# A change to a kernel

A Trainium2 kernel in raw Bass. Each change is traced through the code before it is run; then its result is given, and at the end why.

## The inputs

From the reference program:

~~~python
D_MODEL = 1024
BATCH = 1
SEQ = 512
DEPTH = 1
CHUNK = 64
Q_BLOCK = 2 * CHUNK
MIX_WIDTH = D_MODEL
POOL_WIDTH = MIX_WIDTH // 2
POOL_WINDOWS = (2, 4, 8, 16)
POOL_GROUP = POOL_WIDTH // len(POOL_WINDOWS)
ATTN_WIDTH = MIX_WIDTH - POOL_WIDTH
ATTN_HEADS = 8
HEAD_DIM = ATTN_WIDTH // ATTN_HEADS
IN_WIDTH = POOL_WIDTH + 3 * ATTN_WIDTH + ATTN_HEADS
PEER_HEADS = 8
PEER_KEYS = 128
PEER_EXPERTS = PEER_KEYS * PEER_KEYS
PEER_QUERY = 256
PEER_TOPK = 16
PEER_TOKEN_BLOCK = 128
EPS = 1e-6
kernel_name = "hybrid_pool_fox_peer_block"
_drawn_inputs = setup_inputs
def setup_inputs(seed: int = 0) -> dict:
    key = jax.random.key(seed)
    ks = jax.random.split(key, 16)
    f32 = jnp.float32
    nrm = lambda k, shape, s: jax.random.normal(k, shape, f32) * s
    return {
        "x": jax.random.normal(ks[0], (BATCH, SEQ, D_MODEL), f32),
        "norm1_g": 1.0 + nrm(ks[1], (DEPTH, D_MODEL), 0.02),
        "w_in": nrm(ks[2], (DEPTH, D_MODEL, IN_WIDTH), D_MODEL ** -0.5),
        "b_forget": jax.random.uniform(ks[3], (DEPTH, ATTN_HEADS), f32, 1.0, 4.0),
        "q_norm_g": 1.0 + nrm(ks[4], (DEPTH, ATTN_HEADS, HEAD_DIM), 0.02),
        "k_norm_g": 1.0 + nrm(ks[5], (DEPTH, ATTN_HEADS, HEAD_DIM), 0.02),
        "w_pool": nrm(ks[6], (DEPTH, len(POOL_WINDOWS), POOL_GROUP, POOL_GROUP), POOL_GROUP ** -0.5),
        "pool_scale": 1.0 + nrm(ks[7], (DEPTH, POOL_WIDTH), 0.02),
        "w_out": nrm(ks[8], (DEPTH, MIX_WIDTH, D_MODEL), MIX_WIDTH ** -0.5),
        "norm2_g": 1.0 + nrm(ks[9], (DEPTH, D_MODEL), 0.02),
        "w_query": nrm(ks[10], (DEPTH, D_MODEL, PEER_HEADS * PEER_QUERY), D_MODEL ** -0.5),
        "peer_sub_keys": nrm(ks[11], (DEPTH, 2, PEER_KEYS, PEER_QUERY // 2), (PEER_QUERY // 2) ** -0.5),
        "expert_u": nrm(ks[12], (DEPTH, PEER_EXPERTS, D_MODEL), D_MODEL ** -0.5),
        "expert_v": nrm(ks[13], (DEPTH, PEER_EXPERTS, D_MODEL), PEER_HEADS ** -0.5),
    }
def setup_inputs(seed=0):
    import zlib
    import numpy as np
    out = dict(_drawn_inputs(seed))
    spreads = {}
    factors = {'q_norm_g': 17.762, 'k_norm_g': 17.301, 'pool_scale': 8.341, 'norm2_g': 12.949}
    for name, (base, spread) in spreads.items():
        noise = np.random.default_rng([zlib.crc32(name.encode()), seed]).standard_normal(out[name].shape)
        drawn = base * np.exp(spread * noise) if base else spread * noise
        out[name] = __import__('jax').numpy.asarray(drawn.astype(out[name].dtype))
    for name, factor in factors.items():
        out[name] = (out[name] * factor).astype(out[name].dtype)
    return out
~~~

## The kernel

This version passes the check below. Parts that the changes do not touch are left out, as marked.

~~~python
import concourse.bass as bass
from concourse import mybir
from contextlib import ExitStack
F32 = mybir.dt.float32
F32R = mybir.dt.float32r
U32 = mybir.dt.uint32
BF16 = mybir.dt.bfloat16
ALU = mybir.AluOpType
ACT = mybir.ActivationFunctionType
AX = mybir.AxisListType
P = 128
T = 512
D = 1024
KD = D // P
TB = T // P
HEADS, DH = 8, 64
WINDOWS = (2, 4, 8, 16)
PH = 8
TOPK = 16
NKEY = 128
NCH = 128
PAD = 16
EPS = 1e-6
LOWEST = -3.0e38
VALUES = (0, 1, 2, 3)
F_W, F_LOW = 4, 32
QK_W = tuple(range(5, 13))
POOL_W, OUT_W, EARLY_W = 13, 17, 25
UP_EARLY = 4
NQ = 2 * PH
QUERY_W = EARLY_W + UP_EARLY
UP_W = QUERY_W + NQ
V_W = UP_W + NCH - UP_EARLY
END_W = V_W + NCH
RAW, SPLIT = 3, 4
FIRST = P
DT = T - FIRST
DB = DT // P
ROWS = 8
PICKS = PH * TOPK
FEW = 32
AT = DT - FEW
DOTS = FEW + PICKS
GROUP = 4
GROUPS = DT // GROUP
HALF = 64
HALVES = DT // HALF
KEPT = 2
SENT = HALVES - KEPT
HALF_GROUPS = HALF // GROUP
QUAD = 4
QUADS = NCH // QUAD
LOADS = 3
VRAW = 7
UNITS = ((3, 0), (0, 0), (3, 1), (0, 1), (1, 0), (1, 1), (2, 0), (2, 1))
DOTS_OF = {(3, 1): (2, 1, 2, 1), (0, 1): (2, 3, 2, 3), (1, 0): (2, 2, 2, 2), (1, 1): (2, 2, 2, 2),
           (2, 0): (2, 2, 3, 3), (2, 1): (3, 2, 3, 2)}
UPS_RETR, UPS_SOFT, UPS_GATE = 60, 6, 48
UP_SOFT = UP_EARLY + UPS_RETR
UP_GATE = UP_SOFT + UPS_SOFT
UP_REST = UP_GATE + UPS_GATE
CHUNK_GROUPS = GROUPS // UPS_GATE
TAIL_W = UP_W + UP_REST - UP_EARLY
UPS_FEW = 36
MOVE_QUERY, MOVE_UP, FEW_GELU = 11, 8, 40
ROWS_AT, ROWS_AGAIN = (-1, 4, 12), 41
DOTS_RETR = FEW + 20
DOTS_WAIT, DOTS_SOFT = 5, 11
DOTS_GATE = DOTS_RETR + DOTS_SOFT
GATE_DOTS, GATE_ROWS = 86, 86
DOTS_LATE = 6
SPLITS_ON_POOL = True
PIECES = 8
LINE = 512
LEFT_EDGE = 2176
C_ID, C_MASK, C_IOTA, C_BLOCK, C_ONES, C_CNT = 0, 128, 256, 384, 512, 640
N_CONST = 704
G1, G2, QG, KG, PS, BF = 0, 8, 16, 20, 24, 28
N_VEC = 128
def program(nc, xvT, wst, consts, w_pool, keysT, uT, u, v, out):
    g_dram = nc.dram_tensor("gates_dram", (SENT, P, NCH, HALF), F32, kind="Internal").ap()
    a_dram = nc.dram_tensor("a_dram", (NCH // 2, P, 2, AT), F32, kind="Internal").ap()
    f_dram = nc.dram_tensor("forget_dram", (HEADS, T), F32, kind="Internal").ap()
    v_rows = v.rearrange("c p n -> (c p) n")
    xT = xvT[:, N_VEC:].rearrange("p (k t) -> p k t", t=T)
    ctx = ExitStack()
    with ctx:
        def sb(name, shape, dt=F32, where=ctx, side=None):
            return where.enter_context(nc.sbuf_tensor(name, shape, dt, side=side))
        def sem(name):
            return ctx.enter_context(nc.semaphore(name))
        cst = sb("cst", [P, N_CONST])
        sb("to_line", [P, (-LEFT_EDGE // 4 - N_CONST) % (LINE // 4)])
        keys = sb("keys", [P, 2, NKEY])
        identr = sb("identr", [P, P], F32R)
        edge = ExitStack()
        edges = sb("edges", [P, 120], F32, edge, "right")
        rmin = edges[:, 0:2 * TB].rearrange("p (b o) -> p b o", o=2)
        rsum = edges[:, 2 * TB:4 * TB].rearrange("p (b o) -> p b o", o=2)
        dense = ExitStack()
        xv = sb("xv", [P, N_VEC + KD * T], F32, dense, "right")
        vec, x = xv[:, 0:N_VEC], xv[:, N_VEC:].rearrange("p (k t) -> p k t", t=T)
        hh = sb("hh", [P, KD, T], F32R, dense, "right")
        hl = sb("hl", [P, KD, T], F32R, dense, "right")
        dense.close()
        late = ExitStack()
        xraw = sb("xraw", [P, VRAW - RAW, D], F32, late, "right")
        gt = [sb(f"gt{i}", [P, SENT, QUAD * HALF], F32, late, "right") for i in (1, 2)]
        wf = [sb(f"wf{i}", [P, QUAD, AT], F32, late, "right") for i in (1, 2)]
        Wh = [sb("Wh1", [P, QUAD, DT], F32R, late, "right")]
        Wl = [sb("Wl1", [P, QUAD, DT], F32R, late, "right")]
        raw = sb("raw", [P, RAW, D])
        wh = sb("wh", [P, SPLIT, D], F32R)
# ... lines 114 to 145 left out
        few.close()
        picked = sb("picked", [P, ROWS, D], where=ups)
        picks = sb("picks", [P, PICKS], U32, ups)
        pick_a = sb("pick_a", [P, PICKS], where=ups)
# ... lines 150 to 154 left out
        gates.close()
        gt.insert(0, sb("gt0", [P, SENT, QUAD * HALF], where=ups))
        wf.insert(0, sb("wf0", [P, QUAD, AT], where=ups))
        Wh.insert(0, sb("Wh0", [P, QUAD, DT], F32R, ups))
        Wl.insert(0, sb("Wl0", [P, QUAD, DT], F32R, ups))
        ups.close()
        retr = ExitStack()
        sc = sb("sc", [P, NQ, TB, NKEY], where=retr)
        qh = sb("qh", [P, 2, T], where=retr)
        sc2 = sb("sc2", [P, 4, NKEY], where=retr)
        kv = sb("kv", [P, 8, TOPK], where=retr)
        ku = sb("ku", [P, 8, TOPK], U32, where=retr)
        cand = sb("cand", [P, 4, TOPK, TOPK], where=retr)
        cand2 = sb("cand2", [P, 4, TOPK * TOPK], where=retr)
        pos = sb("pos", [P, 4, TOPK], U32, where=retr)
        ab = sb("ab", [P, 2, 4, TOPK], U32, where=retr)
        hit = sb("hit", [P, 2, 4, TOPK, TOPK], where=retr)
        best = sb("best", [P, TB, PH, TOPK], where=retr)
        ge = sb("ge", [P, TB, PH, TOPK], where=retr)
        gs = sb("gs", [P, TB, PH], where=retr)
        gr = sb("gr", [P, TB, PH], where=retr)
        listed = sb("listed", [P, PICKS], U32, retr)
        moved = sb("moved", [P, FEW], U32, retr)
        few_a = sb("few_a", [P, 2, FEW], where=retr)
        retr.close()
        y = gbuf[:, 0, :, :].rearrange("p c t -> p (c t)")
        low = [ctx.enter_context(nc.psum_tensor(f"bank{i}", [P, T], F32)) for i in range(6)]
        wide = ctx.enter_context(nc.psum_tensor("wide", [P, 2 * T], F32))
        bank = low + [wide[:, 0:T], wide[:, T:2 * T]]
        H_BANKS = (0, 3)
        GP = 2
        SS, PV = 2, 3
        S_BANK, PT_BANK = 4, 6
        GATE_BANK, IOTA_BANK = 4, 5
        LIST_BANK = 2
# ... lines 190 to 232 left out
        picks_ready, rows_t_ready = sem("picks_ready"), sem("rows_t_ready")
        row_in = [sem(f"row_in{i}") for i in range(ROWS)]
        dots_done, pick_gelu, pick_ready = sem("dots_done"), sem("pick_gelu"), sem("pick_ready")
        first_init, first_added = sem("first_init"), sem("first_added")
        x_free = sem("x_free")
        gt_in = [sem(f"gt_in{i}") for i in range(LOADS)]
        at_in = [sem(f"at_in{i}") for i in range(LOADS)]
        wf_ready, W_hi, W_lo = sem("wf_ready"), sem("W_hi"), sem("W_lo")
        v_lo = sem("v_lo")
# ... lines 242 to 244 left out
        FREE_BANKS = 2
        BLOCKS = {1: (0, 1), 2: (2,), 3: (3,)}
        PIECES_OF = {1: ((0, 0), (0, 1), (1, 1)), 2: ((0, 2), (1, 2), (2, 2)), 3: ((0, 3), (1, 3), (2, 3), (3, 3))}
# ... lines 248 to 262 left out
        def sums(i):
            return [(5, "ss", i), (6, "norm", i)]
        stages = [("norm1", 0, [])] + [("proj", n, []) for n in VALUES]
        stages += [("proj", F_W, []), ("columns", 0, []), ("proj", QK_W[0], []), ("proj", QK_W[1], sums(0))]
        stages += [("proj", QK_W[2], sums(1)), ("proj", QK_W[3], [(3, "parts", 2)])]
        stages += pair(0, QK_W[4]) + pair(1, QK_W[6]) + pair(2, POOL_W) + pair(3, POOL_W + 2)
        stages += [("begin", OUT_W, []), ("turn", (3, 3), []), ("mean", 3, [])]
        stages += [("begin", OUT_W + 1, []), ("poolmix", 2, []), ("pv", 3, [])]
        stages += [("proj", OUT_W, [(7, "poolmix", 3)])] + [("proj", OUT_W + m, []) for m in range(1, KD)]
        stages += [("norm2", 0, []), ("early", 0, [])]
        in_turn = [s for what, i, inner in stages for s in [(w, j) for _, w, j in inner] + [(what, i)]]
        def kind(n):
            return ("f" if n == F_W else "v" if n in VALUES else "qk" if n in QK_W else "pool" if n < OUT_W
                    else "out")
        def z_of(n):
            return QK_W.index(n) if n in QK_W else n - POOL_W + len(QK_W)
        def bank_of(n):
            return n % 2
        def taken(n):
            return {"f": (f_taken, 1), "out": (x1_ready, n - OUT_W + 1)}.get(kind(n)) or (zc_ready, z_of(n) + 1)
        BEGUN, LEFT = (4, 5, 6), (0, 1, 7, 2, 3)
        SQ_QK, SQ_OUT = KD, 2 * KD
        POOL_HI = tuple(range(QK_W[4] + 3, OUT_W + 3)) if SPLITS_ON_POOL else ()
        def made_hi(n):
            return n + 1 - sum(m <= n for m in POOL_HI)
        def block_of(c, b, o):
            return 2 * TB * c + 2 * b + o
        def turned(c, r, o):
            return 6 * c + 2 * (r - 1) + o + 1
        def saved(c, r, o):
            return 8 * c + (2 * (o + 1) if r == 1 else 2 * r + o + 1)
        def a_of(j):
            return act_a[:, (j // 2) % 2, j % 2, :]
        def done_up(j):
            return j - UP_EARLY + NQ + 1
        def by_dve(n):
            return (n - V_W) % QUAD == QUAD - 1 if n >= V_W else n >= TAIL_W and (n - TAIL_W) % 2 == 1
        def low_done(n):
            return v_lo if by_dve(n) else w_lo, sum(by_dve(m) == by_dve(n) for m in range(n + 1))
        def raw_of(n):
            s = (n - V_W) % VRAW
            return raw[:, n % RAW, :] if n < V_W else raw[:, (V_W + s) % RAW, :] if s < RAW else xraw[:, s - RAW, :]
        def landed(n):
            c = n - V_W
            return (raw_in[n % RAW], 16 * (n // RAW + 1)) if n < V_W else (v_in[c % VRAW], 16 * (c // VRAW + 1))
        def rows_after(n):
            c, gate, rest = n - UP_W, UP_GATE - UP_EARLY, UP_REST - UP_EARLY
            first = FEW + ROWS + gate - ROWS_AGAIN
            tail = DOTS - first - GATE_ROWS
            def beside(j):
                if j < ROWS:
                    return ROWS_AT[0] + j // 2
                if j < FEW // 2:
                    return ROWS_AT[1] + j - ROWS
                if j < FEW + ROWS:
                    return ROWS_AT[2] + j - FEW // 2
                return ROWS_AGAIN + j - FEW - ROWS
            retr = [j for j in range(first) if c == beside(j)]
            gates = [first + i for i in range(GATE_ROWS) if c == gate + i * UPS_GATE // GATE_ROWS]
            last = [first + GATE_ROWS + i for i in range(tail) if c == rest + i * (NCH - UP_REST - 1) // tail]
            downs = [DOTS + i for i in range(PICKS) if n == (V_W + i - 2 if i >= ROWS else V_W - 2 + i // 2)]
            return retr + gates + last + downs
        def row_in_x(k):
            return (in_x[k // 2] if k else in_row), 16
        def few_gates(q):
            return gbuf[:, KEPT - 1, QUAD * q:QUAD * q + QUAD, HALF - FEW:HALF]
        block = ctx.enter_context(nc.Block())
        @block.sync
        def _(sp):
            def load_x(i):
                sp.dma_start(x[:, 2 * i:2 * i + 2, :], xT[:, 2 * i:2 * i + 2, :]).then_inc(in_x[i], 16)
            def load_first():
                sp.dma_start(raw[:, 0, 0:T], wst[0][:, 0:T]).then_inc(in_half, 16)
                sp.dma_start(xv[:, 0:N_VEC + T], xvT[:, 0:N_VEC + T]).then_inc(in_row, 16)
                sp.dma_start(raw[:, 0, T:], wst[0][:, T:]).then_inc(raw_in[0], 16)
                sp.dma_start(x[:, 1, :], xT[:, 1, :]).then_inc(in_x[0], 16)
                load_x(1)
            def load_quad(q):
                s, chunks = q % LOADS, slice(QUAD * q, QUAD * q + QUAD)
                if q == 0:
                    sp.wait_ge(oh_used, GROUPS)
                    for half in range(2):
                        sp.wait_ge(gp_stored[half], 16 * PIECES * (SENT // 2))
                elif q < LOADS:
                    sp.wait_ge(w_used, V_W)
                else:
                    sp.wait_ge(W_lo, 2 * (q - LOADS + 1))
                sp.dma_start(gt[s][:, :, :], g_dram[:, :, chunks, :].rearrange("h p c t -> p h (c t)"))\
                  .then_inc(gt_in[s], 16)
                for j in range(2):
                    sp.wait_ge(a_out[j], 16 * (q + 1))
                sp.dma_start(wf[s][:, :, :].rearrange("p (g c) t -> p g (c t)", g=2),
                             a_dram[2 * q:2 * q + 2].rearrange("g p c t -> p g (c t)")).then_inc(at_in[s], 16)
            def weights(n):
                if n < EARLY_W:
                    return wst[n]
                if n < QUERY_W:
                    return uT[n - EARLY_W]
                if n < UP_W:
                    return wst[EARLY_W + n - QUERY_W]
                return uT[UP_EARLY + n - UP_W] if n < V_W else v[n - V_W]
            load_first()
            for n in range(1, END_W):
                if n == 4:
                    sp.dma_start(wp[:, :, :], w_pool).then_inc(in_pool, 16)
                    sp.dma_start(keys[:, :, :], keysT).then_inc(in_keys, 16)
                c = n - V_W
                for q in range(QUADS):
                    if c == (-4, 3, 5)[q] if q < LOADS else c == QUAD * q - 6:
                        load_quad(q)
                if RAW <= c < VRAW:
                    sp.wait_ge(x_free, 1)
                elif c >= VRAW:
                    sp.wait_ge(*low_done(n - VRAW))
                elif n >= RAW:
                    sp.wait_ge(*low_done(n - RAW))
                sp.dma_start(raw_of(n), weights(n)).then_inc(landed(n)[0], 16)
                if n in (1, 2):
                    load_x(n + 1)
                if n == 2:
                    sp.dma_start(cst[:, :], consts).then_inc(in_consts, 16)
            sp.wait_ge(dve_copied, 1)
            sp.dma_start(out[0], y[:, 0:D]).then_inc(stored, 16)
            for b in range(DB - 1):
                sp.wait_ge(dve_copied, b + 2)
                sp.wait_ge(act_copied, b + 1)
                sp.dma_start(out[1 + b], y[:, (1 + b) * D:(2 + b) * D]).then_inc(stored, 16)
            sp.wait_ge(dve_copied, DB + 1)
            sp.dma_start(out[DB][:, 0:T], y[:, DB * D:DB * D + T]).then_inc(stored, 16)
            sp.wait_ge(act_copied, DB)
            sp.dma_start(out[DB][:, T:D], y[:, DB * D + T:(DB + 1) * D]).then_inc(stored, 16)
            sp.wait_ge(stored, 16 * (TB + 1))
        @block.gpsimd
        def _(pool):
            for n in range(END_W):
                if n == 0:
                    pool.wait_ge(half_hi, 1)
                    pool.tensor_tensor(wl[:, 0, 0:T], raw[:, 0, 0:T], wh[:, 0, 0:T].bitcast(F32), ALU.subtract)\
                        .then_inc(half_lo, 1)
                    pool.wait_ge(half_lo, 1)
                    pool.wait_ge(early_lo, 1)
                    pool.sem_inc(w_lo, 1)
                elif n == 1:
                    pool.wait_ge(early_lo, 3)
                    pool.sem_inc(w_lo, 1)
                elif n == F_W:
                    of_raw, of_hi, of_lo = (a[:, s, :].rearrange("p (k m) -> p k m", k=KD)
                                            for a, s in ((raw, n % RAW), (wh, n % SPLIT), (wl, n % SPLIT)))
                    heads = slice(F_LOW, F_LOW + HEADS)
                    pool.wait_ge(w_hi, made_hi(n))
                    pool.tensor_copy(of_lo[:, :, 0:HEADS], of_hi[:, :, heads].bitcast(F32)).then_inc(f_split, 1)
                    pool.wait_ge(f_split, 1)
                    pool.tensor_tensor(of_lo[:, :, heads], of_raw[:, :, heads], of_hi[:, :, heads].bitcast(F32),
                                       ALU.subtract).then_inc(w_lo, 1)
                elif not by_dve(n):
# ... lines 418 to 431 left out
                for j in rows_after(n):
                    if j in (0, FEW // 2):
                        pool.wait_ge(moved_in, 16 * (P // FEW) * (1 if j == 0 else 2))
                        pool.wait_ge(rows_t_ready, 1)
                    elif j == FEW:
                        pool.wait_ge(picks_ready, 1)
                    if j >= DOTS + ROWS:
                        pool.wait_ge(first_added, j - DOTS - ROWS + 1)
                    elif j >= ROWS:
                        pool.wait_ge(dots_done, j - ROWS + 1)
                    at = moved[:, j:j + 1] if j < FEW else picks[:, (j - FEW) % PICKS:(j - FEW) % PICKS + 1]
                    pool.indirect_dma_start(out=picked[:, j % ROWS, :], out_offset=None, in_=u if j < DOTS else v_rows,
                                            in_offset=bass.IndirectOffsetOnAxis(ap=at, axis=0))\
                        .then_inc(row_in[j % ROWS], 16)
        @block.scalar
        def _(act):
            split = 0
            def hi_to(last):
                nonlocal split
                while split <= min(last, END_W - 1):
                    n, split = split, split + 1
                    if n in POOL_HI:
                        continue
                    act.wait_ge(*landed(n))
                    if n >= SPLIT:
                        act.wait_ge(w_used, n - SPLIT + 1)
                    part = slice(T, D) if n < 2 else slice(0, D)
                    act.activation(wh[:, n % SPLIT, part], raw_of(n)[:, part], ACT.Copy).then_inc(w_hi, 1)
            def square(i, src):
                if i >= 3:
                    act.wait_ge(sq_used, i - 2)
                act.activation(sq[:, i % 3, :], src, ACT.Square).then_inc(sq_ready, 1)
            def forget(h):
                act.dma_start(nf[:, h % 2, :], f_dram[h:h + 1, :].broadcast_to([P, T])).then_inc(nf_in[h % 2], 16)
            act.preload_act_table_set("natural_log_exp_and_others")
            roots = 0
            for what, i in in_turn:
                if what == "norm1":
# ... lines 470 to 475 left out
                    for k in range(KD):
# ... lines 477 to 479 left out
                        if k == 2:
                            act.wait_ge(*landed(1))
                            act.activation(wh[:, 1, 0:T], raw[:, 1, 0:T], ACT.Copy).then_inc(half_hi, 1)
                            hi_to(1)
                        square(k, x[:, k, :])
                        if k in (0, 3, 5):
                            hi_to((k + 1) // 2)
                elif what == "proj":
                    n = i
                    if n >= 2 and kind(n) != "qk":
                        hi_to(n + 3)
                    if kind(n) == "f":
                        act.wait_ge(w_used, F_W + 1)
# ... lines 493 to 501 left out
                    elif kind(n) in ("qk", "pool"):
# ... lines 503 to 511 left out
                        if kind(n) == "qk":
                            hi_to(n + 3)
                        if n == QK_W[0]:
                            act.wait_ge(f_done, 1)
# ... lines 516 to 566 left out
                if what == "norm1":
                    hi_to(SPLIT)
                if what in ("norm1", "ss", "norm2"):
                    act.wait_ge(var_ready, roots + 1)
# ... lines 571 to 576 left out
                if what == "norm1":
                    hi_to(SPLIT + 1)
                if what == "norm2":
                    for k in range(KD):
# ... lines 581 to 583 left out
                        if k in (0, 3, 6):
                            hi_to(EARLY_W + 3 + k // 3)
                        act.activation(hh[:, k, :], bank[H_BANKS[k % 2]][:, :], ACT.Copy).then_inc(h_hi, 1)
                if what == "early":
                    for j in range(UP_EARLY):
                        act.wait_ge(early_scaled, j + 1)
                        act.activation(a_of(j), bank[S_BANK + j][:, 0:AT], ACT.Gelu).then_inc(early_done, 1)
                        hi_to(EARLY_W + j + SPLIT)
                        if j % 2:
                            act.wait_ge(early_done, j + 1)
# ... lines 594 to 598 left out
            for whole, part in ((hh, few_h), (hl, few_l)):
                act.activation(part.rearrange("p k (q t) -> p k q t", t=FEW),
                               whole[:, :, T - FEW:T].bitcast(F32).unsqueeze(2).broadcast_to([P, KD, P // FEW, FEW]),
                               ACT.Copy).then_inc(few_copied, 1)
            def save_scores(k):
                act.wait_ge(sc_prod, k + 1)
                act.activation(sc[:, k, :, :].rearrange("p b k -> p (b k)"), bank[S_BANK + k % 2][:, :], ACT.Copy)\
                   .then_inc(sc_saved, 1)
            def move_list(half):
                act.wait_ge(listed_ready, half + 1)
                size = FEW // 2
                for q in range(P // FEW):
                    first = PICKS // 2 * half + size * q
                    act.dma_start(moved[FEW * q:FEW * (q + 1), size * half:size * (half + 1)],
                                  listed[P - FEW:P, first:first + size]).then_inc(moved_in, 16)
            for k in range(NQ):
                n = QUERY_W + k
                if k == MOVE_QUERY:
                    move_list(0)
                act.wait_ge(w_used, n + 1)
                if k >= 2:
                    act.wait_ge(sc_prod, k - 1)
                act.activation(qh[:, k % 2, :], bank[n % 2][:, :], ACT.Copy).then_inc(out_done, 1)
                hi_to(n + SPLIT)
                if k:
                    save_scores(k - 1)
            save_scores(NQ - 1)
            def up(j):
                n = UP_W + j - UP_EARLY
                if j % 2 == 0:
                    act.wait_ge(a_out[(j // 2) % 2], 16 * (j // 4))
                act.wait_ge(w_used, n + 1)
                act.activation(a_of(j), bank[n % 2][:, 0:AT], ACT.Gelu).then_inc(out_done, 1)
                hi_to(n + SPLIT)
                if j % 2:
                    act.wait_ge(out_done, done_up(j))
                    act.dma_start(a_dram[j // 2], act_a[:, (j // 2) % 2, :, :]).then_inc(a_out[(j // 2) % 2], 16)
            for j in range(UP_EARLY, UP_SOFT):
                if j == UP_EARLY + MOVE_UP:
                    move_list(1)
                if j == UP_EARLY + FEW_GELU:
                    act.wait_ge(dots_done, FEW)
                    act.activation(few_a[:, 0, :], few_a[:, 0, :], ACT.Gelu).then_inc(few_gelu, 1)
                up(j)
            act.wait_ge(gd_ready, 1)
            act.activation(ge[:, :, :, :], best[:, :, :, :], ACT.Exp).then_inc(ge_ready, 1)
            for j in range(UP_SOFT, UP_GATE - 1):
                up(j)
            for a in range(2):
                act.wait_ge(tr_ready, a + 1)
                act.activation(slotT[:, a, 0:DT], bank[S_BANK + a][:, 0:DT], ACT.Copy).then_inc(tr_saved, 1)
            act.wait_ge(tr_saved, 2)
            act.activation(bank[IOTA_BANK][:, 0:P], iota, ACT.Copy).then_inc(tr_saved, 1)
            up(UP_GATE - 1)
            act.wait_ge(few_scaled, 1)
            act.activation(slotT[:, 2, 0:DT], bank[GATE_BANK][:, 0:DT], ACT.Copy).then_inc(tr_saved, 1)
            act.wait_ge(tr_saved, 4)
            for j in range(UP_GATE, UP_REST):
                odd = CHUNK_GROUPS * (j - UP_GATE) + 1
                act.wait_ge(oh_equal, odd // 2 + 1)
                for t in range(GROUP):
                    act.activation(oh[:, odd % 2, 0, t, :], oh[:, odd % 2, 0, t, :], ACT.Copy,
                                   scale=slotT[:, 2, GROUP * odd + t:GROUP * odd + t + 1]).then_inc(oh_scaled, 1)
                for g in range(CHUNK_GROUPS * (j - UP_GATE), CHUNK_GROUPS * (j - UP_GATE + 1)):
                    half, at = g // HALF_GROUPS, GROUP * (g % HALF_GROUPS)
                    if at == 0 and half >= 2:
                        act.wait_ge(gp_stored[half % 2], 16 * PIECES * (half // 2))
                    act.wait_ge(oh_used, g + 1)
                    act.activation(gbuf[:, half % 2, :, at:at + GROUP],
                                   bank[GP + g % 2][:, :].rearrange("j (t i) -> j i t", t=GROUP), ACT.Copy)\
                       .then_inc(gp_used, 1)
                up(j)
                full, piece = divmod(CHUNK_GROUPS * (j - UP_GATE + 1) // (HALF_GROUPS // PIECES), PIECES)
                if 1 <= full <= SENT:
                    half, rows = full - 1, slice(piece * NCH // PIECES, (piece + 1) * NCH // PIECES)
                    if piece == 0:
                        act.wait_ge(gp_used, FREE_BANKS + HALF_GROUPS * full)
                    act.dma_start(g_dram[half, :, rows, :], gbuf[:, half % 2, rows, :])\
                       .then_inc(gp_stored[half % 2], 16)
            def weights_hi(q):
                if q >= 2:
                    act.wait_ge(w_used, V_W + QUAD * (q - 1))
                act.activation(Wh[q % 2][:, :, AT:DT], few_gates(q), ACT.Copy).then_inc(W_hi, 1)
                act.wait_ge(wf_ready, 3 * (q + 1))
                act.activation(Wh[q % 2][:, :, 0:AT], wf[q % LOADS][:, :, :], ACT.Copy).then_inc(W_hi, 1)
            for j in range(UP_REST, NCH):
                if j == NCH - 1:
                    weights_hi(0)
                up(j)
            for q in range(1, QUADS):
                hi_to(V_W + QUAD * q)
                weights_hi(q)
                if q == 1:
                    act.wait_ge(dots_done, DOTS)
                    act.activation(pick_a[:, :], pick_a[:, :], ACT.Gelu).then_inc(pick_gelu, 1)
            hi_to(END_W - 1)
            for b in range(DB):
                act.wait_ge(y_done, 2 * b + 2)
                act.activation(y[:, (1 + b) * D + T:(2 + b) * D], bank[2 * b + 1][:, :], ACT.Copy).then_inc(act_copied, 1)
        @block.tensor
        def _(pe):
            def three(dst, ah, al, bh, bl, start, stop):
                pe.matmul(dst, ah, bh, start=start, stop=False)
                pe.matmul(dst, ah, bl, start=False, stop=False)
                return pe.matmul(dst, al, bh, start=False, stop=stop)
            def project(dst, s, right_h, right_l, between=None, order=range(KD), at=slice(0, T), first=0, last=KD - 1):
                for k in order:
                    if between is not None:
                        between(k)
                    done = three(dst, wh[:, s, k * P:(k + 1) * P], wl[:, s, k * P:(k + 1) * P],
                                 right_h[:, k, at], right_l[:, k, at], k == first, k == last)
                if order[-1] == last:
                    done.then_inc(w_used, 1)
            def sum_square(i):
                if i < 2:
                    pe.wait_ge(sq_ready, SQ_QK + i + 1)
                    done = pe.matmul(bank[SS][:, :], block_ones, sq[:, (SQ_QK + i) % 3, :], start=True, stop=True)
                else:
                    pe.wait_ge(blockr_ready, 1)
                    pe.wait_ge(sq_lo, i - 1)
                    pe.matmul(bank[SS][:, :], blockr[:, :], sq_high[:, :], start=True, stop=False)
                    done = pe.matmul(bank[SS][:, :], blockr[:, :], sq_low[:, :], start=False, stop=True)
                done.then_inc(sq_used, 1)
            def sum_all(used):
                pe.wait_ge(sq_used, used)
                pe.matmul(bank[SS][:, :], ones, newt[:, :], start=True, stop=True).then_inc(ss_done, 1)
            pe.wait_ge(zeroed, 1)
            for columns in (T, T, T // 2):
                pe.matmul(bank[PV][:, 0:columns], pm[:, 0:P], pm[:, 0:columns], start=True, stop=True)
            last_in_bank = {}
            def free_bank(n):
                if bank_of(n) in last_in_bank:
                    pe.wait_ge(*taken(last_in_bank[bank_of(n)]))
                last_in_bank[bank_of(n)] = n
            def run(what, i, inner):
                if what == "norm1":
                    for n in VALUES[:3]:
                        run("proj", n, [])
                    pe.wait_ge(in_consts, 16)
                    sum_all(KD)
# ... lines 739 to 743 left out
                elif what == "proj":
# ... lines 745 to 774 left out
                    def between(k):
                        if n == OUT_W and k < 4:
                            pe.wait_ge(pool_lo, k + 1)
                        elif n == OUT_W:
                            pe.wait_ge(att_lo, k - 3)
                        for at, w, j in inner:
                            if at == k:
                                run(w, j, [])
# ... lines 783 to 792 left out
                    project(bank[bank_of(n)][:, :], n % SPLIT, *((hh, hl) if kd == "out" else (mh, ml)), between,
                            LEFT if begun else range(KD), first=BEGUN[0] if begun else 0,
                            last=LEFT[-1] if begun else KD - 1)
                elif what == "begin":
                    pe.wait_ge(w_lo, i + 1)
                    free_bank(i)
                    project(bank[bank_of(i)][:, :], i % SPLIT, hh, hl,
                            lambda k: pe.wait_ge(att_lo, k - 3), BEGUN, first=BEGUN[0])
                elif what == "ss":
                    pe.wait_ge(col_ready, 2)
# ... lines 803 to 851 left out
                    def first_early(k):
                        if k == KD - 3:
                            sum_all(3 * KD)
                        pe.wait_ge(g_lo, KD + k + 1)
# ... lines 856 to 864 left out
            def rows_to_wide(high, low_, tokens):
                for kk in range(KD):
                    at = slice(kk * P, (kk + 1) * P)
                    pe.matmul(wide[:, at], high[:, kk, tokens], identr[:, :], start=(kk % 4 == 0), stop=False)
                    last = pe.matmul(wide[:, at], low_[:, kk, tokens], identr[:, :], start=False, stop=(kk % 4 == 3))
                last.then_inc(rows_t_ready, 1)
            def scores(k):
                pe.wait_ge(out_done, k + 1)
                pe.wait_ge(early_done, UP_EARLY)
                if k >= 2:
                    pe.wait_ge(sc_saved, k - 1)
                for b in range(TB):
                    last = pe.matmul(bank[S_BANK + k % 2][:, b * P:(b + 1) * P], qh[:, k % 2, b * P:(b + 1) * P],
                                     keys[:, k % 2, :], start=True, stop=True)
                last.then_inc(sc_prod, 1)
# ... lines 880 to 892 left out
            def up(n, static, between=None, low=None):
                if low is None:
                    pe.wait_ge(w_lo, n + 1)
                else:
                    pe.wait_ge(*low)
                pe.wait_ge(out_done, n - (QUERY_W + 1))
                project(bank[static % 2][:, 0:AT], static % SPLIT, hh, hl, between, at=slice(FIRST, FIRST + AT))
            def ups_of(first, count):
                static = UP_W + first - UP_EARLY
                with pe.Fori(0, count // SPLIT) as it:
                    for i in range(SPLIT):
                        up(it * SPLIT + (static + i), static + i)
                for n in range(static + count - count % SPLIT, static + count):
                    up(n, n)
            def turn(a):
                for b in range(DB):
                    last = pe.transpose(bank[S_BANK + a % 2][:, b * P:(b + 1) * P],
                                        sel[:, a, 1 + b, :, :].rearrange("p h k -> p (h k)"), ident)
                last.then_inc(tr_ready, 1)
            def turn_gates(k):
                if k == KD - 1:
                    pe.wait_ge(tr_saved, 1)
                    turn(2)
            ups_of(UP_EARLY, UPS_FEW)
            pe.wait_ge(dots_done, FEW)
            rows_to_wide(hh, hl, slice(0, FIRST))
            ups_of(UP_EARLY + UPS_FEW, UPS_RETR + UPS_SOFT - 1 - UPS_FEW)
            pe.wait_ge(sel_ready, 1)
            pe.wait_ge(sc_saved, NQ)
# ... lines 922 to 924 left out
            up(last_soft, last_soft, turn_gates)
            with pe.Fori(0, UPS_GATE // SPLIT) as it:
                for i in range(SPLIT):
                    def frames(k):
# ... lines 929 to 942 left out
                    up(it * SPLIT + static, static, frames)
            for n in range(TAIL_W, V_W):
                up(n, n, low=low_done(n))
            def residual(b, done):
                for half in range(2):
                    for kk in range(4):
                        last = pe.matmul(bank[done + half][:, kk * P:(kk + 1) * P], x[:, 4 * half + kk, b * P:(b + 1) * P],
                                         ident, start=(kk == 0), stop=(b == 0 and kk == 3), is_transpose=True)
                return last
# ... lines 952 to 960 left out
            def quad(q, s, last):
                pe.wait_ge(W_lo, 2 * (q + 1))
                for c in range(QUAD):
                    static = V_W + QUAD * s + c
                    if c == QUAD - 1:
                        pe.wait_ge(v_lo, q + low_done(V_W + c)[1])
                    else:
                        pe.wait_ge(w_lo, q * (QUAD - 1) + low_done(V_W + c)[1])
                    end = last and c == QUAD - 1
                    for b in range(DB):
                        for half in range(2):
# ... lines 972 to 976 left out
                    if not end:
                        done.then_inc(w_used, 1)
            with pe.Fori(0, QUADS // 2 - 1) as it:
                for s in range(2):
                    quad(it * 2 + s, s, False)
            for s in range(2):
                quad(QUADS - 2 + s, s, s == 1)
        @block.vector
        def _(dve):
            count = 0
            def lo_part(i, k, hi_done, lo_done, high, low, whole):
                dve.wait_ge(hi_done, i + 1)
                dve.tensor_tensor(low[:, k, :], whole, high[:, k, :].bitcast(F32), ALU.subtract)\
                   .then_inc(lo_done, 1)
            def step(instruction):
                nonlocal count
                count += 1
                instruction.then_inc(dve_done, 1)
            def fence():
                dve.wait_ge(dve_done, count)
# ... lines 997 to 1003 left out
            def add_square(k, i):
                if k:
                    dve.wait_ge(sq_ready, i + 1)
                if k == 1:
                    dve.tensor_tensor(bank[SS][:, :], sq[:, (i - 1) % 3, :], sq[:, i % 3, :], ALU.add).then_inc(sq_used, 2)
                elif k:
                    dve.wait_ge(sq_used, i)
                    dve.tensor_tensor(newt[:, :] if k == KD - 1 else bank[SS][:, :], bank[SS][:, :], sq[:, i % 3, :],
                                      ALU.add).then_inc(sq_used, 1)
            def times_gain(i, g, high, low):
                k = i % KD
                if i % KD >= 2:
                    dve.wait_ge(g_lo, i - 1)
                dve.tensor_scalar(zc[:, k % 2, :], x[:, k, :], vec[:, g + k:g + k + 1], None, ALU.mult)\
                   .then_inc(g_ready, 1)
                add_square(k, k if i < KD else SQ_OUT + k)
                lo_part(i, k, g_hi, g_lo, high, low, zc[:, k % 2, :])
            def low_weights(n, part):
                dve.tensor_tensor(wl[:, n, part], raw[:, n, part], wh[:, n, part].bitcast(F32), ALU.subtract)\
                   .then_inc(early_lo, 1)
            for what, i in in_turn:
# ... lines 1025 to 1134 left out
                elif what == "mean":
                    g, z = i, len(QK_W) + i
                    w = WINDOWS[g]
                    dve.wait_ge(zc_ready, z + 1)
# ... lines 1139 to 1186 left out
                elif what == "scale":
                    c, r = i
                    first, end = BLOCKS[r][0], BLOCKS[r][-1] + 1
                    dve.wait_ge(e_ready, block_of(c, end - 1, 1) + 1)
                    step(dve.reciprocal(rrec[:, first:end, :], rsum[:, first:end, :]))
                    fence()
                    for b in BLOCKS[r]:
# ... lines 1194 to 1201 left out
            def dot(j):
                if j in (0, FEW):
                    dve.wait_ge(rows_t_ready, 1 + j // FEW)
                dve.wait_ge(row_in[j % ROWS], 16 * (j // ROWS + 1))
                if j:
                    dve.wait_ge(dots_done, j)
                dve.scalar_tensor_tensor(picked[:, j % ROWS, :], picked[:, j % ROWS, :], 1.0, wide[:, :], ALU.mult, ALU.mult,
                                         accum_out=few_a[:, 0, j:j + 1] if j < FEW else pick_a[:, j - FEW:j - FEW + 1])\
                   .then_inc(dots_done, 1)
            taken_dots = 0
            def dots_to(n):
                nonlocal taken_dots
                while taken_dots < n:
                    dot(taken_dots)
                    taken_dots += 1
# ... lines 1217 to 1279 left out
            def list_picks(b, heads, of):
                fence()
                return dve.scalar_tensor_tensor(of.rearrange("p (h k) -> p h k", k=TOPK), sel[:, 0, b, heads, :],
                                                float(NKEY), sel[:, 1, b, heads, :], ALU.mult, ALU.add)
# ... lines 1284 to 1337 left out
            def add_row(i):
                j = DOTS + i
                dve.wait_ge(row_in[j % ROWS], 16 * (j // ROWS + 1))
                if i:
                    dve.wait_ge(first_added, i)
                else:
                    dve.wait_ge(pick_gelu, 1)
                    dve.tensor_tensor(pick_a[:, :], pick_a[:, :], pick_gate[:, :], ALU.mult).then_inc(pick_ready, 1)
                    dve.wait_ge(pick_ready, 1)
                    dve.wait_ge(first_init, 1)
                dve.scalar_tensor_tensor(wide[:, :], picked[:, j % ROWS, :], pick_a[:, i:i + 1], wide[:, :],
                                         ALU.mult, ALU.add).then_inc(first_added, 1)
            def split_lo(n):
                dve.wait_ge(w_hi, made_hi(n))
                dve.tensor_tensor(wl[:, n % SPLIT, :], raw_of(n), wh[:, n % SPLIT, :].bitcast(F32), ALU.subtract)\
                   .then_inc(v_lo, 1)
            def sent_product(q):
                s = q % LOADS
                of = wf[s][:, :, 0:SENT * HALF].rearrange("p c (h t) -> p c h t", t=HALF)
                dve.wait_ge(gt_in[s], 16 * (q // LOADS + 1))
                dve.wait_ge(at_in[s], 16 * (q // LOADS + 1))
                dve.tensor_tensor(of, gt[s][:, :, :].rearrange("p h (c t) -> p c h t", c=QUAD), of, ALU.mult)\
                   .then_inc(wf_ready, 1)
            def kept_product(q):
                chunks = slice(QUAD * q, QUAD * q + QUAD)
                for half in range(KEPT):
                    first = (SENT + half) * HALF
                    size = min(HALF, AT - first)
                    of = wf[q % LOADS][:, :, first:first + size]
                    dve.tensor_tensor(of, gbuf[:, half, chunks, 0:size], of, ALU.mult).then_inc(wf_ready, 1)
            def weights_lo(q):
                dve.wait_ge(W_hi, 2 * (q + 1))
                dve.tensor_tensor(Wl[q % 2][:, :, AT:DT], few_gates(q), Wh[q % 2][:, :, AT:DT].bitcast(F32), ALU.subtract)\
                   .then_inc(W_lo, 1)
                dve.wait_ge(wf_ready, 3 * (q + 1))
                dve.tensor_tensor(Wl[q % 2][:, :, 0:AT], wf[q % LOADS][:, :, :], Wh[q % 2][:, :, 0:AT].bitcast(F32),
                                  ALU.subtract).then_inc(W_lo, 1)
            late_splits = [n for n in range(TAIL_W, V_W) if by_dve(n)]
            left = DOTS - DOTS_LATE - taken_dots
            for i, n in enumerate(late_splits):
                split_lo(n)
                dots_to(DOTS - DOTS_LATE - left + (i + 1) * left // len(late_splits))
            dve.wait_ge(gp_used, FREE_BANKS + GROUPS)
            sent_product(0)
            kept_product(0)
            dots_to(DOTS)
            weights_lo(0)
            sent_product(1)
            kept_product(1)
            for q in range(1, QUADS + 1):
                first = QUAD * (q - 1)
                split_lo(V_W + first + QUAD - 1)
                add_row(first)
                if q + 1 < QUADS:
                    sent_product(q + 1)
                add_row(first + 1)
                if q < QUADS:
                    weights_lo(q)
                add_row(first + 2)
                if q + 1 < QUADS:
                    kept_product(q + 1)
                add_row(first + 3)
            dve.wait_ge(first_added, PICKS)
            dve.tensor_copy(y[:, 0:D], wide[:, :]).then_inc(dve_copied, 1)
            for b in range(DB):
                dve.wait_ge(y_done, 2 * b + 1)
                dve.tensor_copy(y[:, (1 + b) * D:(1 + b) * D + T], bank[2 * b][:, :]).then_inc(dve_copied, 1)
_OUT = "out_dram"
def _constants(np):
    c = np.zeros((P, N_CONST), np.float32)
    p = np.arange(P)
    c[:, C_ID:C_ID + P] = np.eye(P)
    c[:, C_MASK:C_MASK + P] = np.where(p[None, :] <= p[:, None], 0.0, 1.0e30)
    c[:, C_IOTA:C_IOTA + P] = p[None, :]
    c[:, C_BLOCK:C_BLOCK + P] = p[:, None] // DH == p[None, :] // DH
    c[:, C_ONES:C_ONES + P] = 1.0
    for g, w in enumerate(WINDOWS):
        c[:, C_CNT + PAD * g:C_CNT + PAD * (g + 1)] = 1.0 / np.minimum(np.arange(PAD) + 1, w)
    return c
def kernel(x, norm1_g, w_in, b_forget, q_norm_g, k_norm_g, w_pool, pool_scale, w_out,
           norm2_g, w_query, peer_sub_keys, expert_u, expert_v):
    import numpy as np
    import concourse.bacc as bacc
    from concourse.bass_utils import run_bass_kernel_spmd
    a = {n: np.asarray(v) for n, v in dict(x=x, n1=norm1_g, wi=w_in, bf=b_forget, qg=q_norm_g, kg=k_norm_g,
                                           wp=w_pool, ps=pool_scale, wo=w_out, n2=norm2_g, wq=w_query,
                                           sk=peer_sub_keys, u=expert_u, v=expert_v).items()}
    def column_chunks(w):
        n = w.shape[1] // P
        return w.reshape(KD, P, n, P).transpose(2, 1, 0, 3).reshape(n, P, KD * P)
    wi = a["wi"][0]
    forget = np.pad(wi[:, 4 * T:], ((0, 0), (F_LOW, P - F_LOW - HEADS)))
    cols = column_chunks(wi[:, :4 * T])
    values = wi[:, 3 * T:4 * T].reshape(4, 2, P, T).transpose(0, 2, 1, 3).reshape(4, P, 2 * T)
    qk = [cols[o + c] for c in range(4) for o in (4, 8)]
    wst = np.concatenate([values, column_chunks(forget), qk, cols[0:4], column_chunks(a["wo"][0]),
                          column_chunks(a["wq"][0])])
    per_channel = [a["n1"][0].reshape(8, P).T, a["n2"][0].reshape(8, P).T, a["qg"][0].reshape(4, P).T,
                   a["kg"][0].reshape(4, P).T, a["ps"][0].reshape(4, P).T,
                   np.pad(a["bf"][0], (0, P - HEADS))[:, None]]
    vecs = np.pad(np.concatenate(per_channel, axis=1), ((0, 0), (0, N_VEC - BF - 1)))
    ins = {
        "xvT": np.concatenate([vecs, a["x"][0].T.reshape(KD, P, T).transpose(1, 0, 2).reshape(P, KD * T)], axis=1),
# ... lines 1441 to 1451 left out
    aps = [nc.dram_tensor(n, v.shape, mybir.dt.from_np(v.dtype), kind="ExternalInput").ap() for n, v in ins.items()]
    aps.append(nc.dram_tensor(_OUT, (TB, P, D), F32, kind="ExternalOutput").ap())
# ... lines 1454 to 1457 left out
~~~

## The check

Each version is built for the chip and then run in the instruction-level simulator with its race detector on. The run must end, and the outputs must be finite and agree with the reference within bounds. A version can fail by a data race, a semaphore race, a deadlock, NaN or inf, wrong values, a read of memory that it has not written, or a refusal by the build. The simulator fills memory that was never written with NaN and refuses most reads of bytes that still belong to an earlier tile.

## Change 1, to the kernel above

~~~diff
--- before.py
+++ after.py
@@ -55,15 +55,17 @@
 UNITS = ((3, 0), (0, 0), (3, 1), (0, 1), (1, 0), (1, 1), (2, 0), (2, 1))
 DOTS_OF = {(3, 1): (2, 1, 2, 1), (0, 1): (2, 3, 2, 3), (1, 0): (2, 2, 2, 2), (1, 1): (2, 2, 2, 2),
            (2, 0): (2, 2, 3, 3), (2, 1): (3, 2, 3, 2)}
-UPS_RETR, UPS_SOFT, UPS_GATE = 60, 6, 48
+UPS_RETR, UPS_SOFT, UPS_GATE = 65, 6, 48
 UP_SOFT = UP_EARLY + UPS_RETR
 UP_GATE = UP_SOFT + UPS_SOFT
 UP_REST = UP_GATE + UPS_GATE
 CHUNK_GROUPS = GROUPS // UPS_GATE
 TAIL_W = UP_W + UP_REST - UP_EARLY
-UPS_FEW = 36
-MOVE_QUERY, MOVE_UP, FEW_GELU = 11, 8, 40
-ROWS_AT, ROWS_AGAIN = (-1, 4, 12), 41
+UPS_FEW = 44
+MOVE_QUERY, MOVE_UP, FEW_GELU = 14, 11, 47
+ROWS_AT = (0, 0, 1, 1, 2, 2, 3, 3, 6, 7, 8, 11, 12, 14, 15, 16, 17, 18, 19, 21, 22, 24, 25, 26, 27, 28, 29, 30, 32, 33,
+           35, 36, 37, 38, 39, 40, 42, 43, 45, 46, 48, 49, 50, 51, 53, 54, 55, 56, 57, 58, 59, 60, 61, 62, 63, 64, 65, 66,
+           67, 68, 69, 69, 70, 70)
 DOTS_RETR = FEW + 20
 DOTS_WAIT, DOTS_SOFT = 5, 11
 DOTS_GATE = DOTS_RETR + DOTS_SOFT
@@ -307,17 +309,9 @@
             return (raw_in[n % RAW], 16 * (n // RAW + 1)) if n < V_W else (v_in[c % VRAW], 16 * (c // VRAW + 1))
         def rows_after(n):
             c, gate, rest = n - UP_W, UP_GATE - UP_EARLY, UP_REST - UP_EARLY
-            first = FEW + ROWS + gate - ROWS_AGAIN
+            first = len(ROWS_AT)
             tail = DOTS - first - GATE_ROWS
-            def beside(j):
-                if j < ROWS:
-                    return ROWS_AT[0] + j // 2
-                if j < FEW // 2:
-                    return ROWS_AT[1] + j - ROWS
-                if j < FEW + ROWS:
-                    return ROWS_AT[2] + j - FEW // 2
-                return ROWS_AGAIN + j - FEW - ROWS
-            retr = [j for j in range(first) if c == beside(j)]
+            retr = [j for j in range(first) if c == ROWS_AT[j]]
             gates = [first + i for i in range(GATE_ROWS) if c == gate + i * UPS_GATE // GATE_ROWS]
             last = [first + GATE_ROWS + i for i in range(tail) if c == rest + i * (NCH - UP_REST - 1) // tail]
             downs = [DOTS + i for i in range(PICKS) if n == (V_W + i - 2 if i >= ROWS else V_W - 2 + i // 2)]
@@ -368,7 +362,7 @@
                     sp.dma_start(keys[:, :, :], keysT).then_inc(in_keys, 16)
                 c = n - V_W
                 for q in range(QUADS):
-                    if c == (-4, 3, 5)[q] if q < LOADS else c == QUAD * q - 6:
+                    if c == (-3, 3, 5)[q] if q < LOADS else c == QUAD * q - 6:
                         load_quad(q)
                 if RAW <= c < VRAW:
                     sp.wait_ge(x_free, 1)
@@ -686,9 +680,10 @@
                     weights_hi(0)
                 up(j)
             for q in range(1, QUADS):
-                hi_to(V_W + QUAD * q)
+                hi_to(V_W + QUAD * q - (q == 1))
                 weights_hi(q)
                 if q == 1:
+                    hi_to(V_W + QUAD)
                     act.wait_ge(dots_done, DOTS)
                     act.activation(pick_a[:, :], pick_a[:, :], ACT.Gelu).then_inc(pick_gelu, 1)
             hi_to(END_W - 1)
@@ -1387,11 +1382,13 @@
             for q in range(1, QUADS + 1):
                 first = QUAD * (q - 1)
                 split_lo(V_W + first + QUAD - 1)
+                if q == 1:
+                    weights_lo(q)
                 add_row(first)
                 if q + 1 < QUADS:
                     sent_product(q + 1)
                 add_row(first + 1)
-                if q < QUADS:
+                if 1 < q < QUADS:
                     weights_lo(q)
                 add_row(first + 2)
                 if q + 1 < QUADS:
~~~

### Trace

1. The diff, in order.
- Constants: `UPS_RETR` 60 to 65, `UPS_FEW` 36 to 44, `MOVE_QUERY`, `MOVE_UP`, `FEW_GELU` to 14, 11, 47. They shift where up-projection chunks meet retrieval, gates and tail on every engine.
- `ROWS_AT` becomes an explicit table and `ROWS_AGAIN` goes. This touches the `picked` ring, `row_in` and `dots_done`.
- `rows_after` reads that table.
- SP: `load_quad(0)` moves from c = -4 to c = -3. It touches `gt[0]`, `wf[0]`, `oh_used`, `gp_stored`, `a_out`.
- Act: `hi_to` before `weights_hi(1)` is one chunk shorter, and the rest comes after it.
- DVE: `weights_lo(1)` moves ahead of `add_row(0)`.

2. Derived numbers. `QUERY_W` = 29, `UP_W` = 45, `V_W` = 45 + 124 = 169, `END_W` = 297. Old: `UP_SOFT` 64, `UP_GATE` 70, `UP_REST` 118, `TAIL_W` 159. New: 69, 75, 123 and 164. An up j uses weight n = 41 + j. Gate ups were n = 111..158 and are now j = 75..122, n = 116..163. The tail was n = 159..168 and is now 164..168.

3. Do the PE loops still cover every chunk? `ups_of(UP_EARLY, 44)` covers 45..88 in 11 trips. `ups_of(48, 65 + 6 - 1 - 44)` has count 26, static 89: six trips give 89..112, then 113 and 114 are unrolled. The last soft chunk is 115, and the gate loop has 48 // 4 = 12 trips, to 163. The coverage is complete. Slots come from `static % SPLIT`, so the new phase stays consistent.

4. Is the row table complete and in order? Its length is 8 + 22 + 28 + 6 = 64. `tail` = 160 - 64 - 86 = 10. Gate rows sit at c = 71 + i*48//86, that is 71..118. Last rows sit at c = 119 + i*4//10, giving 119,119,119,120,120,121,121,121,122,122. Down rows begin at n = 167, which is c = 122, after rows 158 and 159 in the returned list. Every j from 0 to 287 is issued once and in order, so ring slot `j % ROWS` and the `row_in` counts still match.

5. Do the tail splits balance? `by_dve` gives 165 and 167. `low_done(172)` is `v_lo` 3, and `quad` waits for `q + 3`, which agrees. If the gate phase leaves 149 dots done (`DOTS_GATE` 63 + `GATE_DOTS` 86), `left` is 5 and the targets are 151 and 154. Row 150 is issued beside n = 164 after 143 dots, and row 153 beside n = 165 after 146, so both are available. The dot placement inside retrieve is left out, so its waits are not judged.

6. Now the SP hunk. In the loop over n, c = -3 means n = 166. `load_quad(0)` is called before `sp.dma_start(raw_of(n), weights(n))` of that same n. It begins with `sp.wait_ge(oh_used, GROUPS)`, with `GROUPS` = 384 // 4 = 96. Weight 166 is therefore not even issued until PE has used all 96 gate groups. Who needs weight 166 before that?

7. Act splits weights in `up(j)`: after the Gelu it calls `hi_to(n + SPLIT)`, and `hi_to` runs `act.wait_ge(*landed(n))`.
- First gate trip, j = 75: n = 116, `hi_to(120)`.
- Middle trip, j = 99: n = 140, `hi_to(144)`.
- j = 120: n = 161, `hi_to(165)`; 165 was issued without the quad wait.
- j = 121: n = 162, `hi_to(166)`, waiting on `raw_in[166 % 3]` = `raw_in[1]` for 16 * 56 = 896. That increment comes only from the weight-166 load behind `load_quad(0)`.

8. Can `oh_used` reach 96 while Act stands at j = 121? At the top of trip j, Act scales the odd group `odd = CHUNK_GROUPS * (j - UP_GATE) + 1`. For j = 121 that is 93, and for j = 122 it is 95. The four scaling activations of group 95 on `oh[:, 1, 0, t, :]`, each with `.then_inc(oh_scaled, 1)`, thus stand in trip 122, behind the blocked `hi_to(166)` of trip 121 in the same instruction stream. Trip 121 itself waits only for `oh_used` 93 and 94.

9. Might PE use group 95 without that scale? `frames` is partly left out. The printed Act code settles the need: it rewrites group 95's `oh` in place with `slotT` gates, then waits `oh_used >= 96` and copies group 95's product to `gbuf`. PE counting group 95 earlier would mean a matmul on unscaled data, with an unordered in-place write beside its read. The base, which passes, must therefore have PE wait for `oh_scaled` there. No other printed engine scales that group.

10. The ring is then:
- Act, trip 121, waits for weight 166.
- SP, before weight 166, waits for `oh_used` 96.
- PE, group 95, waits for the scale.
- The scale stands in Act trip 122.

No timing opens it, because each link is program order or a semaphore threshold.

11. Was the ring open before? Old gate trips ended at j = 117, n = 158, with `hi_to(162)`. `load_quad(0)` stood at n = 165, three weights beyond anything Act asked for inside the gate loop. Five more retrieval ups move the gate loop's last requests to 166 and 167, while the quad load moved by only one. The old order closed; the new order crosses.

12. Other waits in `load_quad(0)`: `gp_stored[half]` needs 16*8*2 = 256 each. Stores run while (j - 74) // 8 is 1..4, that is j = 82..113, before the block. `a_out` 16 is met from the first pairs. Only `oh_used` is out of reach.

13. The Act and DVE reorderings near q = 1. Act would do `hi_to(172)`, `weights_hi(1)`, then `hi_to(173)`. `weights_hi(1)` needs `wf_ready` 6, which `sent_product(1)` and `kept_product(1)` supply before the DVE loop. DVE `split_lo(172)` has its high part from `hi_to(172)`. `weights_lo(1)` needs `W_hi` 4, supplied before the pick Gelu, and `add_row(0)` comes later. Slot 1 of `Wh` and `Wl` has no earlier quad. No cycle appears there.

14. List moves: `move_list(0)` now precedes query 14 and `move_list(1)` precedes up j = 15. Pool asks for the moved entries beside c = 0 and c = 15 (row 16 has `ROWS_AT[16]` = 17). Weight c = 15 for Pool needs Act's `hi_to(60)` at j = 15, after `move_list(1)`, and rows 0..7 need only the first list. The wait on `dots_done` 32 at j = 51 (n = 92) needs row 31, beside c = 36, n = 81, which is earlier. No printed line closes a cycle here.

15. Weighing. Steps 6 to 10 give a cycle on every schedule, just before the last gate groups finish. The remaining hunks show no certain fault before it, and the unseen retrieve lines could at most add an earlier one. The forecast is a hang with Act, SP and PE waiting on each other, plus Pool and DVE behind them.

Verdict before the run: it deadlocks (chance of passing: 3 in 100).

### Result

The version deadlocked.

~~~text
DeadlockException: Deadlock detected!
simulate(): machine quiescent with 7 timeline(s) still parked — deadlock:
  Core 0: SP waits for PE, PE waits for ACT, ACT waits for SP.
  The program has branches, so an instruction said to be still to come may never run.
  Core 0: SP is stuck at I-392 (EventSemaphore, just before kernel.py:344): oh_used (Sem183) is 95 and must be >= 96. PE I-6951 (Matmult, kernel.py:934) adds 1 on each pass of its loop, and PE is stuck in that loop at I-7120; 7 more instructions would add to it.
  Core 0: PE is stuck at I-7120 (RegisterAlu, just before kernel.py:934): oh_scaled (Sem186) is 188 and must be >= 192. ACT I-4400 (Activation, kernel.py:654) would add 1, but comes 3 instructions after I-4395, where ACT is stuck; 3 more instructions would add to it.
  Core 0: ACT is stuck at I-4395 (EventSemaphore, just before kernel.py:453): raw_in1 (Sem117) is 880 and must be >= 896. SP I-398 (DMACopy, kernel.py:373) would add 16, but comes 4 instructions after I-392, where SP is stuck.
  Core 0: PL is stuck at I-1814 (TensorTensor, kernel.py:424): w_hi (Sem126) is 158 and must be >= 159. ACT I-4396 (Activation, kernel.py:453) would add 1, but comes 1 instruction after I-4395, where ACT is stuck; 130 more instructions would add to it.
  Core 0: DVE is stuck at I-9713 (TensorTensor, kernel.py:1347): w_hi (Sem126) is 158 and must be >= 160. ACT I-4396 (Activation, kernel.py:453) would add 1, but comes 1 instruction after I-4395, where ACT is stuck; 130 more instructions would add to it.
~~~

## Trying a fix

Steps 6 to 10 found this ring: `oh_used` 95 of 96, `oh_scaled` 188 of 192, `raw_in1` 880 of 896. `load_quad(0)` must stand behind every weight that ACT awaits before scaling group 95. The last is 166, so c = -2, before weight 167, is the earliest place.

~~~diff
--- before.py
+++ after.py
@@ -363,5 +363,5 @@
                 c = n - V_W
                 for q in range(QUADS):
-                    if c == (-3, 3, 5)[q] if q < LOADS else c == QUAD * q - 6:
+                    if c == (-2, 3, 5)[q] if q < LOADS else c == QUAD * q - 6:
                         load_quad(q)
                 if RAW <= c < VRAW:
~~~

Weight 166 now precedes the quad wait, so trip 121 ends and trip 122 scales group 95. That trip asks for weight 167 only after `oh_used` 96. The late split of 167 and the first product also come after the gates, and no buffer is written earlier. What remains is the untried tail: the DVE split of 167, rows 155 to 159, and the reordered `weights_lo(1)`. Their printed waits close no cycle, so a pass is likely. Chance of passing: 87 in 100.

The patched version passed the check.

The run confirms that with `load_quad(0)` before weight 167 the ring is gone and no later fault shows; the patched version was not run on a chip. The patch cures the fault and gives up only the one-weight-earlier quad load. A place before weight 168 or 169 would also precede no weight that the gate loop needs to finish. The forecast's "no buffer is written earlier" is false: weight 166 now enters `raw[:, 1, :]` before `oh_used` 96, guarded by `low_done(163)`.

## Why change 1 failed

The deciding rule, from code and message, is that a queue blocked in a wait issues nothing behind it. What protected the first kernel was distance: its gate loop ended at `hi_to(162)`, and its quad load stood before weight 165. A chip would hang too: the Trainium skill's page "Debugging Trainium Hangs" names an unsatisfiable set of semaphore waits as a usual cause.

The trace in hindsight. Steps 6 to 8 decided it.

One false point, in step 14: "beside c = 0 and c = 15". Row 16 is `ROWS_AT[16]` = 17, so the second list is awaited after c = 17, n = 62, whose split Act makes at j = 17; `move_list(1)` still comes first at j = 15.

Step 9 inferred PE's `oh_scaled` wait from partly left-out `frames`; the message confirms it. Step 5 took 149 dots as an assumption about unseen dot placement. The doubt in steps 5 and 15 about a fault in the retrieve lines is settled by the runs: the first reached group 95 and the patched version passed. The reorderings of step 13 stand in the patched version.

To carry over. When a change shifts a loop's chunk numbers, recompute the furthest weight that its read-ahead (`hi_to(n + SPLIT)`) asks for before the loop's last counted work, and check that the loading queue issues that weight before any wait on the same loop's final count.
